# Two transformer blocks with pooling, several attention branches and RMS norms

A Trainium2 kernel in Tile, and a series of changes to it. Each change is traced through the code, then its result is given.

The kernel runs two blocks over 1024 tokens of width 1024, splitting float32 operands into high and low `F32R` parts so that a product becomes three matmuls on TensorE. A build-time scheduler, `Flow`, steps Python generators called lanes: among lanes whose events are due it takes the one with the lowest priority number, and so fixes the order in which instructions are emitted. `stream_lane` works through a list of projection items, each with weights in `R.W` slots and parts in `R.pp` slots, while other lanes do scores, transposes, value products, norms and gates. Rings such as `R.W`, `R.S`, `R.O` and `R.T` model tile slots at build time; Tile adds the semaphores and gives out the real slots. Results pass between stages through DRAM tensors such as `mix_d`, `ag_d`, `d_d` and `mg_d`.

## The inputs

The reference program's inputs, by name, type and shape:

~~~text
x: float32 [1, 1024, 1024]
w_in: float32 [1, 1024, 2304]
pool_w: float32 [1, 4, 128, 128]
pool_scale: float32 [1, 512]
attn_sinks: float32 [1, 8]
w_out: float32 [1, 1024, 1024]
norm_pre: float32 [1, 1024]
norm_post: float32 [1, 1024]
positions_2: int32 [1, 1024]
attn_norm_g_2: float32 [1, 1024]
w_in_2: float32 [1, 1024, 8096]
b_gate_2: float32 [1, 2048]
mla_q_norm_g_2: float32 [1, 256]
mla_kv_norm_g_2: float32 [1, 128]
w_uq_2: float32 [1, 256, 768]
w_ukv_2: float32 [1, 128, 1024]
w_o_mla_2: float32 [1, 512, 1024]
w_o_dil_2: float32 [1, 512, 1024]
w_out_2: float32 [1, 1024, 1024]
final_norm_g_2: float32 [1024]
~~~

## The kernel

This version passes the check below. Parts that the changes do not touch are left out, as marked.

~~~python
from contextlib import ExitStack
import concourse.bass as bass
import concourse.tile as tile
from concourse import mybir
from concourse._compat import with_exitstack
F32 = mybir.dt.float32
F32R = mybir.dt.float32r
I32 = mybir.dt.int32
AF = mybir.ActivationFunctionType
ALU = mybir.AluOpType
PSUM = bass.MemoryType.PSUM
S = 1024
D = 1024
EPS = 1e-6
KT = 8
C_D1 = 0
C_W = 256
C_M2 = 640
C_IC = 768
C_FREQ = 832
C_ID = 833
C_N = 961
BIG = 1e30
# ... lines 24 to 57 left out
):
# ... lines 59 to 61 left out
    pool = lambda name, bufs, **k: ctx.enter_context(tc.tile_pool(name=name, bufs=bufs, **k))
# ... lines 63 to 75 left out
    def share_banks(s, o, t):
        nonlocal psS, psO, psT
        banks.close()
        psS = banks.enter_context(tc.tile_pool(name="psS", bufs=s, space=PSUM))
        psO = banks.enter_context(tc.tile_pool(name="psO", bufs=o, space=PSUM))
        if t:
            psT = banks.enter_context(tc.tile_pool(name="psT", bufs=t, space=PSUM))
    share_banks(2, 2, 2)
    first = ExitStack()
    xp = first.enter_context(tc.tile_pool(name="xp", bufs=1, side="right"))
    x0 = [xp.tile([128, D], F32, name=f"x{t}") for t in range(4)]
    x0 += [cp.tile([128, D], F32, tag="c", name=f"x{t}") for t in range(4, 8)]
    cc = cst.tile([128, C_ID], F32, name="cc")
    nc.sync.dma_start(x0[0], x[0:128, :])
    idt = cst.tile([128, 128], F32, name="idt")
    nc.sync.dma_start(idt, consts[:, C_ID:C_ID + 128])
    ident = idt
    mhalf = cst.tile([128, 4], F32, name="mhalf")
    nc.gpsimd.memset(mhalf, -0.5)
    def C(name="c", dt=F32):
        return cp.tile([128, 1024], dt, tag="c", name=name)
    def sub_lo(eng, lo, src, hi):
        eng.tensor_tensor(out=lo, in0=src, in1=hi.bitcast(F32), op=ALU.subtract)
    def raw_w():
        return wraw_p.tile([128, KT, 128], F32, tag="wraw", name="wraw")
    def split_w(raw, kt=KT, n=128):
        wh = wts.tile([128, KT, 128], F32R, tag="whi", name="whi")[:, :kt, :n]
        wl = wts.tile([128, KT, 128], F32R, tag="wlo", name="wlo")[:, :kt, :n]
# ... lines 104 to 116 left out
    def tokens(half):
        return slice(512 * half, 512 * half + 512)
    def proj_half(w, h, half, kt=KT, ps=None):
        if ps is None:
            ps = pp.tile([128, 512], F32, tag="pp", name="pp")
# ... lines 122 to 124 left out
    def bcast(src, n, name):
        t = C(name)
        nc.sync.dma_start(t[:, :n], src.partition_broadcast(128))
        return t
    def rstd_of(ss, n):
        shape = list(ss.shape)
        ms = sm.tile(shape, F32, tag="ms", name="ms")
        nc.vector.tensor_scalar(out=ms, in0=ss, scalar1=1.0 / n, scalar2=EPS, op0=ALU.mult, op1=ALU.add)
        rs = sm.tile(shape, F32, tag="rs", name="rs")
        nc.gpsimd.tensor_tensor(out=rs, in0=ms, in1=mhalf[:, :shape[1]], op=ALU.pow)
        return rs
    def new_H():
        return (hp.tile([128, KT, S], F32R, tag="H", name="Hh"), hp.tile([128, KT, S], F32R, tag="H", name="Hl"))
    def flat(ap):
        return ap.rearrange("p a b -> p (a b)")
    class Ev:
        def __init__(self, t=None):
            self.t = t
    class Max:
        def __init__(self, *evs):
            self.evs = evs
        @property
        def t(self):
            ts = [e.t for e in self.evs]
            return None if None in ts else max(ts)
    class Of:
        def __init__(self, f):
            self.f = f
        @property
        def t(self):
            return self.f()
    class Ring:
        def __init__(self, n):
            self.q = [Ev(0.0) for _ in range(n)]
        @property
        def t(self):
            return min((e.t for e in self.q if e.t is not None), default=None)
        def free(self):
            return sum(e.t is not None for e in self.q)
        def take(self):
            i = min((e.t, i) for i, e in enumerate(self.q) if e.t is not None)[1]
            self.q[i] = Ev()
            return self.q[i]
    class Flow:
        HOP, SLACK = 0.15, 0.7
        def __init__(self):
            self.now, self.lanes, self.idle = 0.0, [], []
            self.busy = dict(a=[], v=[], g=[])
# ... lines 173 to 187 left out
        def chain(self, *ops, at=None):
            t = self.now + 0.2 if at is None else at
            for e, us in ops:
                t = self.op(e, us, t + self.HOP) if e in self.busy else t + us
            return t
        def load(self, us=4.0):
            return Ev(self.chain(("a", 1.05), ("v", 1.3), at=self.now + us))
        def add(self, gen, prio):
            lane = [prio, gen, ()]
            self.step(lane)
            if lane[2] is not None:
                self.lanes.append(lane)
                self.lanes.sort(key=lambda l: l[0])
            return lane
        def step(self, lane):
            lane[2] = next(lane[1], None)
        def run(self, *until):
            while any(l[2] is not None for l in until):
                best = None
                for lane in self.lanes:
                    ts = [e.t for e in lane[2]]
                    if None in ts:
                        continue
                    at = max(ts, default=0.0)
                    at += self.SLACK if at > 0.0 else 0.0
                    if at <= self.now:
                        best = (self.now, lane)
                        break
                    if best is None or at < best[0]:
                        best = (at, lane)
                if best is None:
                    raise RuntimeError("nothing can go on: " + ", ".join(f"{l[0]} {l[1].__name__} {l[1].gi_frame.f_lineno} {[e.t for e in l[2]]}" for l in self.lanes))
                at, lane = best
                if at > self.now:
                    self.idle.append((self.now, at))
                    self.now = at
                self.step(lane)
                if lane[2] is None:
                    self.lanes.remove(lane)
    F = Flow()
    class R:
        pp, W = Ring(2), Ring(3)
        kept = 0
    class Item:
        def __init__(self, loads, parts, done=None):
            self.loads, self.parts, self.done, self.w = loads, parts, done, None
    class Work(list):
        @property
        def t(self):
            return 0.0 if self else None
    stream = Work()
    def load_item(it):
        it.w, it.ready, it.slots = [], [], []
        for f in it.loads:
            it.slots.append(R.W.take())
            it.w.append(f())
            it.ready.append(F.load())
    def ahead():
        for it in stream:
            if it.w is None:
                if len(it.loads) + R.kept > R.W.free():
                    return
                load_item(it)
    def stream_lane():
        while True:
            yield (stream,)
            it = stream[0]
            if it.w is None:
                yield (Of(lambda: 0.0 if R.W.free() >= len(it.loads) + R.kept else None),)
                load_item(it)
            stream.pop(0)
            ahead()
            for (n, rhs, evac, need) in it.parts:
                yield (R.pp, it.ready[n]) + tuple(need)
                slot = R.pp.take()
                ps = pp.tile([128, 512], F32, tag="pp", name="pp")
                yield from paced(ps, [((it.w[n][0][:, k], it.w[n][1][:, k]), r) for k, r in enumerate(rhs) if r])
                slot.t = evac(ps)
            for s in it.slots:
                s.t = F.now
            if it.done:
                it.done()
            ahead()
    pace = [None]
    allowed = Of(lambda: 0.0 if pace[0] is None or pace[0] >= 1 else None)
    def paced(ps, pairs):
        for _ in mm3_lane(ps, pairs):
            yield (allowed,)
            if pace[0] is not None:
                pace[0] -= 1
    def mm3_lane(ps, pairs, cols=512):
        n = len(pairs)
        for i, ((lh, ll), (rh, rl)) in enumerate(pairs):
            if i:
                yield ()
# ... lines 283 to 286 left out
    def rhs_of(h, half, kt=KT):
        c = tokens(half)
        return [(h[0][:, k, c], h[1][:, k, c]) for k in range(kt)]
    def at(us):
        return Ev(F.now + us)
    def once(f, *need):
        yield need
        f()
    class Head:
        def __init__(self, smm, v, tiles, keys, mask, begin, dest, ready, vready, init=None, fill=(), after=None, end=None, scale=0.125):
            self.__dict__.update(locals())
            self.P = []
            self.Pev, self.Pfree = [Ev(), Ev()], [None, None]
            self.sdone, self.vdone = Ev(), Ev()
            self.groups, width = [], 513
            self.last, self.until = {}, {}
            for c, qs in enumerate(keys):
                w = 128 * len(qs)
                if width + w > 512:
                    self.groups.append([])
                    width = 0
                self.groups[-1].append(c)
                width += w
                for (i, _) in qs:
                    self.last[i // 4] = (c, i)
                    self.until[i // 4] = len(self.groups) - 1
            self.parts = [None] * len(self.groups)
            self.gev = [Ev() for _ in self.groups]
            self.gslot = [None] * len(self.groups)
    def score_lane(heads):
        for hd in heads:
            yield (hd.ready[0],)
            hd.begin(hd)
            nm = sm.tile([128, 8], F32, tag="nm", name="nm")
            for half in range(2):
                yield (R.P, hd.ready[half])
                hd.Pfree[half] = R.P.take()
                P = P_p.tile([128, 4, 256], F32, tag="P", name="P")
# ... lines 325 to 328 left out
                for j in range(2):
                    yield (R.S,)
                    slot = R.S.take()
                    ps = psS.tile([128, 2, 256], F32, tag="s", name="pss")
# ... lines 333 to 356 left out
    def turn_lane(heads):
        for hd in heads:
            for n, group in enumerate(hd.groups):
# ... lines 360 to 362 left out
                ps = psT.tile([128, 512], F32, tag="t", name="pst")
                ph = pt_p.tile([128, 512], F32R, tag="ph", name="ph")
                pl = pt_p.tile([128, 512], F32R, tag="pl", name="pl")
# ... lines 366 to 378 left out
    def value_lane(heads):
        for hd in heads:
            o, slots, opened = [None, None], [None, None], set()
            for n in range(len(hd.groups)):
                yield (hd.gev[n], hd.vready)
                for (c, ph, pl, cols) in hd.parts[n]:
# ... lines 385 to 390 left out
                    for (i, x, w) in runs:
                        b = i // 4
                        if o[b] is None:
                            yield (R.O,)
                            slots[b] = R.O.take()
                            o[b] = psO.tile([128, 512], F32, tag="o", name="pso")
                        q0 = 128 * (i % 4)
                        for part in (ph, pl):
                            nc.tensor.matmul(
                                o[b][:, q0:q0 + 128 * w], hd.v(c), part[:, cols + 128 * x:cols + 128 * (x + w)],
                                start=b not in opened, stop=(part is pl and hd.last[b] == (c, i + w - 1)),
                                skip_group_check=True)
                            opened.add(b)
                        F.mm(2, 128 * w)
                    for b in range(2):
                        if hd.last[b][0] == c:
                            t = ot_p.tile([128, 512], F32, tag="ot", name="ot")[0:64]
                            nc.scalar.copy(t, o[b][64:128])
                            hd.dest(hd, b, o[b][0:64], t)
                            slots[b].t = hd.vdone.t = F.chain(("a", 0.6), ("v", 0.9))
                hd.gslot[n].t = F.now
            if hd.end:
                hd.end(hd)
    def V_lane(vt, v, ready, done):
        for a in range(2):
            yield (R.T, ready)
            slot = R.T.take()
            ps = psT.tile([128, 4, 2, 64], F32, tag="t", name="pst")
            for j in range(4):
# ... lines 420 to 425 left out
            slot.t = F.chain(("a", 0.6), ("v", 0.7))
        done.t = slot.t
    cs_d = tc.dram_tile([3, 32, S], F32, name="cs_d")
    def rope_tables():
        ts = [C("rp").rearrange("p (a b) -> p a b", a=4) for _ in range(3)]
        free = [t[:, i] for t in ts for i in range(4)]
        pi = free.pop().bitcast(I32)
        for c in range(4):
            nc.sync.dma_start(pi[32 * c:32 * c + 32], positions[0, 256 * c:256 * c + 256].partition_broadcast(32))
        a, a2, p, r, f = (free.pop() for _ in range(5))
        a1 = free.pop()
        V = nc.vector
        V.tensor_copy(out=a, in_=pi)
# ... lines 439 to 445 left out
        MAGIC = 1.5 * 2.0 ** 23
# ... lines 447 to 457 left out
        TWO_PI = 6.283185307179586
# ... lines 459 to 473 left out
    def norm_lane(xt, gain, H, t, need, done):
        yield (need,)
        ss = sm.tile([128, 1], F32, tag="ss", name="ss")
        xn = P_p.tile([128, 1024], F32, tag="P", name="xn")
# ... lines 478 to 482 left out
        for a in range(2):
            yield (ready, R.T)
            slot = R.T.take()
            ps = psT.tile([128, 4, 128], F32, tag="t", name="pst")
# ... lines 487 to 499 left out
    O_U, O_G, O_Q, O_K, O_V, O_AG = 0, 512, 1024, 1536, 1664, 1792
    def w1(o, j):
        return lambda: load_w(w_in[:, o + 128 * j:o + 128 * j + 128])
    npre = bcast(norm_pre[0], D, "npre")
# ... lines 504 to 512 left out
    scl = cst.tile([128, 4], F32, name="scl")
    nc.sync.dma_start(scl, pool_scale[0].rearrange("(g p) -> p g", p=128), allow_slow_non_contiguous=True)
    nc.vector.tensor_scalar(out=scl, in0=scl, scalar1=0.5, scalar2=None, op0=ALU.mult)
    def wake(n):
        ps = psO.tile([128, 4, 128], F32, tag="o", name="wake")
# ... lines 518 to 521 left out
    h1 = [Ev() for _ in range(8)]
    H1h = [Max(*h1[:4]), Max(*h1[4:])]
    first_lanes = [F.add(norm_lane(x0[t], npre, H1, t, Ev(7.5 + 2.9 * t), h1[t]), 0.1 * t) for t in range(8)]
    def first_wake():
        for t in range(4):
            yield (h1[t],)
            if t < 3:
                wake(4)
    F.add(first_wake(), 0.05)
    a1_pools = ExitStack()
    a1 = a1_pools.enter_context(tc.tile_pool(name="a1", bufs=1))
    a1q = a1_pools.enter_context(tc.tile_pool(name="a1q", bufs=3))
    ks = [a1.tile([128, 2, S], F32R, name=f"ks{i}") for i in range(2)]
    v1 = a1.tile([128, 8, 2, 2, 64], F32R, name="v1")
# ... lines 536 to 539 left out
    vev = Ev()
    aev = [Ev() for _ in range(4)]
    def k_evac(half):
        def f(ps):
            c = tokens(half)
            for i in range(2):
                r, z = slice(64 * i, 64 * i + 64), slice(64 - 64 * i, 128 - 64 * i)
                nc.scalar.copy(ks[i][r, 0, c], ps[r])
                sub_lo(nc.vector, ks[i][r, 1, c], ps[r], ks[i][r, 0, c])
                nc.sync.dma_start(ks[i][z, :, c].bitcast(F32), ks[i][r, :, c].bitcast(F32))
            t = F.chain(("a", 0.6), ("a", 0.6), ("v", 0.7))
            kev[half].t = t + 3.0
            return t
        return f
    def v_evac(half):
        def f(ps):
            nc.scalar.copy(vt1[:, tokens(half)], ps)
            t = F.chain(("a", 0.6))
            if half:
                F.add(V_lane(vt1, v1, Ev(t), vev), 4)
            return t
        return f
    def q_evac(j, half):
        def f(ps):
            if not half:
                qst[j] = [a1q.tile([128, S], F32R, tag="qs", name="qs") for _ in range(2)]
            c = tokens(half)
            for i in range(2):
                r, z = slice(64 * i, 64 * i + 64), slice(64 - 64 * i, 128 - 64 * i)
                nc.scalar.copy(qst[j][i][r, c], ps[r])
                sub_lo(nc.vector, qst[j][i][z, c], ps[r], qst[j][i][r, c])
            qev[j][half].t = t = F.chain(("a", 0.6), ("v", 0.7), ("a", 0.6), ("v", 0.7))
            return t
        return f
    def kept(n):
        def f():
            return split_w(raws[n])
        return f
    def part(n, half, evac, *need, H=None, evs=None):
        return (n, rhs_of(H or H1, half), evac, ((evs or H1h)[half],) + need)
    stream.append(Item([kept(0), kept(1), w1(O_Q, 0)],
                       [part(n, half, e) for half in range(2)
                        for n, e in enumerate((k_evac(half), v_evac(half), q_evac(0, half)))]))
    sink = cst.tile([128, 8], F32, name="sink")
    nc.sync.dma_start(sink, attn_sinks[0].partition_broadcast(128))
    sink8 = cst.tile([128, 8], F32, name="sink8")
    bm = a1.tile([128, 8, 256], F32, name="bm")
# ... lines 587 to 596 left out
    def make_head(h):
# ... lines 598 to 601 left out
        def begin(hd):
            hd.m = sm.tile([128, 8], F32, tag="m", name="m")
            hd.den = sm.tile([128, 8], F32, tag="den", name="den")
        def normalise(hd, P, nm, half, t):
            h4 = slice(4 * half, 4 * half + 4)
            es = sm.tile([128, 4], F32, tag="es", name="es")
# ... lines 608 to 610 left out
            rd = sm.tile([128, 4], F32, tag="rd", name="rd")
# ... lines 612 to 617 left out
        def dest(hd, b, top, bottom):
            if mixed1[j] is None:
                mixed1[j] = a1m.tile([128, S], F32, tag="mixed", name="mixed")
            nc.vector.tensor_tensor(out=mixed1[j][64 * i:64 * i + 64, tokens(b)], in0=top, in1=bottom, op=ALU.add)
        def end(hd):
            if i:
                F.add(once(lambda: gated(j), aev[j]), 3)
# ... lines 625 to 633 left out
    def ag_evac(j, half):
        def f(ps):
            if not half:
                gate1[j] = a1m.tile([128, S], F32, tag="ag", name="ag")
            t = silu2_half(gate1[j], ps, half)
            if half:
                aev[j].t = t
            return t
        return f
    pool_u, pool_ev = {}, [Ev() for _ in range(4)]
    def u_evac(g, half):
        def f(ps):
            if not half:
                pool_u[g] = C("u")
            nc.scalar.copy(pool_u[g][:, tokens(half)], ps)
            t = F.chain(("a", 0.6))
            if half:
                pool_a(g)
            return t
        return f
    def pool_a(g):
# ... lines 655 to 665 left out
        e = sm.tile([128, 16], F32, tag="e", name="e")
        nc.gpsimd.tensor_tensor(out=e, in0=s[:, :16], in1=cc[:, C_IC + 16 * g:C_IC + 16 * g + 16], op=ALU.mult)
        nc.vector.scalar_tensor_tensor(out=s, in0=s, scalar=1.0 / win, in1=u, op0=ALU.mult, op1=ALU.subtract)
        nc.vector.tensor_tensor(out=s[:, :16], in0=e, in1=u[:, :16], op=ALU.subtract)
        spare = lambda n: P_p.tile([128, S], F32R, tag="P", name=n)
        ph = spare("poolh") if g > 1 else C("poolh", F32R)
        pl = spare("pooll") if g > 1 else C("pooll", F32R)
        nc.scalar.copy(ph, s)
        sub_lo(nc.vector, pl, s, ph)
        pool_u[g] = (ph, pl)
        pool_ev[g].t = F.chain(*[("v" if g >= 2 else "g", 1.6)] * (g + 1), ("v", 1.3), ("a", 1.05), ("v", 1.25))
    pool_w2 = {}
    def load_pool_w(gs):
        n = len(gs)
        raw = ot_p.tile([128, 512], F32, tag="ot", name="pwr")[:, :128 * n]
        nc.sync.dma_start(raw.rearrange("p (g n) -> p g n", n=128), pool_w[0, gs[0]:gs[0] + n].rearrange("g p n -> p g n"))
        wh = pt_p.tile([128, 512], F32R, tag="ph", name="pwh")[:, :128 * n]
        wl = pt_p.tile([128, 512], F32R, tag="pl", name="pwl")[:, :128 * n]
        nc.scalar.copy(wh, raw)
        sub_lo(nc.vector, wl, raw, wh)
        R.pt.take().t = F.now
        for i, g in enumerate(gs):
            pool_w2[g] = [t[:, 128 * i:128 * i + 128] for t in (wh, wl)]
    def map0():
        raw = raw_w()[:, :1]
        nc.sync.dma_start(raw[:, 0], pool_w[0, 0])
        w = split_w(raw, 1)
        pool_w2[0] = [t[:, 0] for t in w]
        return w
    pg = {}
    def pg_evac(g, half):
        def f(ps):
            if not half:
                pg[g] = C("pg")
            t = silu2_half(pg[g], ps, half)
            F.add(map_lane(g, half, Ev(t)), 6)
            mixev[half].append(Ev())
            mix_slot[g, half] = mixev[half][-1]
            return t
        return f
    mix_slot = {}
    def map_lane(g, half, ready):
        yield (ready, pool_ev[g], R.S)
        slot = R.S.take()
        c = tokens(half)
        ps = psS.tile([128, 512], F32, tag="s", name="pss")
        ph, pl = pool_u[g]
        mm3(ps, [(pool_w2[g], (ph[:, c], pl[:, c]))])
        F.mm(3)
        gt = pg[g]
# ... lines 716 to 718 left out
        mix_slot[g, half].t = slot.t + 2.2
    def pair_item(w, evac, H=None, evs=None):
        return Item([w], [part(0, half, evac(half), H=H, evs=evs) for half in range(2)])
    for j in range(4):
        if j:
            stream.append(pair_item(w1(O_Q, j), lambda half, j=j: q_evac(j, half)))
        stream.append(pair_item(w1(O_AG, j), lambda half, j=j: ag_evac(j, half)))
        if j in (0, 2):
            stream.append(pair_item(w1(O_U, j // 2), lambda half, j=j: u_evac(j // 2, half)))
        if j == 1:
            stream.append(Item([w1(O_G, 0), map0], [part(0, half, pg_evac(0, half)) for half in range(2)]))
    heads1 = [make_head(h) for h in range(8)]
    F.add(stream_lane(), 50)
    F.run(*first_lanes)
    first.close()
    a1m = a1_pools.enter_context(tc.tile_pool(name="a1m", bufs=2))
    F.add(once(rope_tables, aev[0]), 40)
    lanes = [F.add(score_lane(heads1), 8), F.add(turn_lane(heads1), 6), F.add(value_lane(heads1), 5)]
    for g in (3, 2):
        stream.append(pair_item(w1(O_U, g), lambda half, g=g: u_evac(g, half)))
    F.run(*lanes)
    F.run(*[l for l in F.lanes if l[0] == 3])
    a1_pools.close()
    H2 = new_H()
    y_pools = ExitStack()
    wo_p = y_pools.enter_context(tc.tile_pool(name="wo", bufs=1))
    wo = [wo_p.tile([128, KT, D], F32R, name=f"wo{i}") for i in range(2)]
    def load_cols(dst, src, n):
# ... lines 747 to 750 left out
        sub_lo(nc.vector, dst[1][:, :, c], raw, dst[0][:, :, c])
        return F.load()
    load_pool_w([1, 2, 3])
    stream.append(Item([w1(O_G, g) for g in (1, 2, 3)],
                       [part(n, half, pg_evac(1 + n, half)) for half in range(2) for n in range(3)]))
    woev = [Ev() for _ in range(8)]
    def wo_lane():
        for n in range(8):
            woev[n].t = load_cols(wo, w_out, n).t
            yield (at(2.8),)
# ... lines 761 to 764 left out
    H2h = [Max(*h2[:4]), Max(*h2[4:])]
    def token_loads(src, ready, dst):
        for t in range(8):
            yield (ready(t), R.W)
            slot = R.W.take()
            dst.append((load_w(src[:, 128 * t:128 * t + 128]), slot, F.load(5.0)))
    class Nth:
        def __init__(self, l, n):
            self.l, self.n = l, n
        @property
        def t(self):
            return self.l[self.n][2].t if len(self.l) > self.n else None
    def mix_ready(t):
        def f():
            m = mixev[t // 4]
            return Max(*m).t if len(m) == 8 else None
        return Of(f)
    def pair_banks(t):
        ring, p, tag = ((R.S, psS, "s"), (R.O, psO, "o"))[t % 2]
        return Of(lambda: Max(*ring.q).t), ring, p, tag
    mixw = []
    def y_lane(t):
        free, ring, p, tag = pair_banks(t)
        yield (Nth(mixw, t), free) + tuple(woev)
        if t == 7:
            late_items()
        mx, wslot, _ = mixw[t]
        xt = C("xt")
        nc.sync.dma_start(xt, x[128 * t:128 * t + 128, :])
        slots = [ring.take(), ring.take()]
        ys = [p.tile([128, 512], F32, tag=tag, name="y") for _ in range(2)]
        ss = sm.tile([128, 2], F32, tag="ss2", name="ss2")
        y = C("y")
        for n in range(2):
            c = tokens(n)
            yield from mm3_lane(ys[n], [((mx[0][:, k], mx[1][:, k]), (wo[0][:, k, c], wo[1][:, k, c])) for k in range(KT)])
            nc.scalar.activation(out=y[:, c], in_=ys[n], func=AF.Square, accum_out=ss[:, n:n + 1])
        wslot.t = F.now
        nc.vector.tensor_tensor(out=ss[:, 0:1], in0=ss[:, 0:1], in1=ss[:, 1:2], op=ALU.add)
        rs = rstd_of(ss[:, 0:1], D)
        for n in range(2):
            c = tokens(n)
            nc.vector.scalar_tensor_tensor(out=y[:, c], in0=ys[n], scalar=rs, in1=npost[:, c], op0=ALU.mult, op1=ALU.mult)
        slots[0].t = slots[1].t = F.chain(("a", 0.6), ("v", 0.3), ("g", 0.6), ("v", 0.75), ("v", 0.75))
        nc.vector.tensor_tensor(out=y, in0=y, in1=xt, op=ALU.add)
        nc.sync.dma_start(out[128 * t:128 * t + 128, :] if stop == "x1" else x1_d[128 * t:128 * t + 128, :], y)
        last = F.add(norm_lane(y, ang, H2, t, Ev(F.chain(("v", 1.2), at=slots[0].t)), h2[t]), 1)
        if t < 7:
            yield from y_lane(t + 1)
        else:
            y_end.append(last)
    y_end = []
    F.add(token_loads(mix_d, mix_ready, mixw), 2)
    O_C, O_Z, O_QD, O_KD, O_VD, O_ZD, O_GM, O_GD = 0, 416, 928, 2464, 4000, 5536, 6048, 7072
# ... lines 819 to 821 left out
    a_d = tc.dram_tile([512, S], F32, name="a_d")
    ag_d = tc.dram_tile([512, S], F32, name="ag_d")
    den_d = tc.dram_tile([2, 8, S], F32, name="den_d")
    rd_d = tc.dram_tile([8, S], F32, name="rd_d")
# ... lines 826 to 830 left out
    def w2(o, j):
        return lambda: load_w(W2[:, o + 128 * j:o + 128 * j + 128])
    bgate = cst.tile([128, 16], F32, name="bgate")
    nc.sync.dma_start(bgate, b_gate[0].rearrange("(j p) -> p j", p=128), allow_slow_non_contiguous=True)
    nc.vector.tensor_scalar(out=bgate, in0=bgate, scalar1=0.5, scalar2=None, op0=ALU.mult)
    def to_rows(dst, j, evac):
        box, done = [], Ev()
        def f(half):
            def g(ps):
                if not half:
                    box.append(C("g"))
                t = evac(box[0], ps, half)
                if half:
                    nc.sync.dma_start(dst[128 * j:128 * j + 128, :], box[0])
                    done.t = t + 2.5
                return t
            return g
        return f, done
    def gate_half(j):
        def f(g, ps, half):
            nc.scalar.activation(out=g[:, tokens(half)], in_=ps, func=AF.Tanh, scale=0.5, bias=bgate[:, j:j + 1])
            return F.chain(("a", 0.7))
# ... lines 853 to 862 left out
    RES = (1, 4, 16)
# ... lines 864 to 869 left out
    def late_items():
        stream.append(Item([w2(O_ZD, j) for j in range(2)],
                           [part(j, half, zz[j][0](half), H=H2, evs=H2h) for half in range(2) for j in range(2)]))
        ahead()
    yl = F.add(y_lane(0), 5)
    F.run(yl)
    F.run(*y_end)
    y_pools.close()
    if stop == "x1":
# ... lines 879 to 886 left out
    dt1 = sc.enter_context(tc.tile_pool(name="dilt", bufs=1))
    dq = sc.enter_context(tc.tile_pool(name="dilq", bufs=3))
    dp = sc.enter_context(tc.tile_pool(name="dil", bufs=2))
    cosT = dt1.tile([128, S], F32, name="cosT")
    sinT = dt1.tile([128, S], F32, name="sinT")
# ... lines 892 to 909 left out
    class Unit:
        def __init__(self, j, g):
            self.j, self.g = j, g
            self.kev, self.qev, self.vev = Ev(), Ev(), Ev()
            self.og = None
            self.heads = [self.head(i) for i in range(2)]
        def head(self, i):
# ... lines 917 to 921 left out
            def begin(hd):
                if self.j not in sts:
                    sts[self.j] = dp.tile([128, 2, 3, 2, 8], F32, tag="st", name="st")
                hd.m, hd.den = sts[self.j][:, 0, self.g, i], sts[self.j][:, 1, self.g, i]
            def dest(hd, b, top, bottom):
                if self.og is None:
                    self.og = dp.tile([128, S], F32, tag="og", name="og", bufs=1)
# ... lines 929 to 959 left out
        def q_evac(self):
            box = []
            def f(half):
                def g(ps):
                    e = self.roped(box, ps, half)
                    if half:
                        a = box[0]
                        self.qs = [dq.tile([128, S], F32R, tag="qs", name="qs") for i in range(2)]
                        for i in range(2):
                            r, z = slice(64 * i, 64 * i + 64), slice(64 - 64 * i, 128 - 64 * i)
                            nc.scalar.copy(grouped(self.qs[i][r], self.g), perm(a[r], self.g))
                            sub_lo(nc.vector, grouped(self.qs[i][z], self.g), perm(a[r], self.g), grouped(self.qs[i][r], self.g))
                        self.qev.t = F.chain(("a", 1.7), ("v", 2.0), ("v", 2.0), at=box[1])
                    return e
                return g
            return f
        def k_evac(self):
            box = []
            def f(half):
                def g(ps):
                    e = self.roped(box, ps, half)
                    if half:
                        a = box[0]
                        hi, lo = C("kh", F32R), C("kl", F32R)
                        self.kh = [dq.tile([128, S], F32R, tag="kh", name="khd") for i in range(2)]
                        self.kl = [dq.tile([128, S], F32R, tag="kl", name="kld") for i in range(2)]
                        nc.scalar.copy(grouped(hi, self.g), perm(a, self.g))
                        sub_lo(nc.vector, grouped(lo, self.g), perm(a, self.g), grouped(hi, self.g))
                        for i in range(2):
                            for (part, dup) in ((hi, self.kh[i]), (lo, self.kl[i])):
                                for z in range(2):
                                    nc.sync.dma_start(dup[64 * z:64 * z + 64].bitcast(F32), part[64 * i:64 * i + 64].bitcast(F32))
                        self.kev.t = F.chain(("a", 1.7), ("v", 1.8), at=box[1]) + 3.0
                    return e
                return g
            return f
        def v_evac(self):
            box = []
            def f(half):
                def h(ps):
                    if not half:
                        box.append(C("vt"))
                    vt, g = box[0], self.g
                    if g:
                        m = 512 // RES[g]
                        nc.scalar.copy(grouped(vt, g)[:, :, m * half:m * half + m], perm(ps, g))
                    elif half == 0:
                        nc.scalar.copy(vt[:, 64:576], ps)
                    else:
                        nc.scalar.copy(vt[:, 576:1024], ps[:, :448])
                        nc.scalar.copy(vt[:, 0:64], ps[:, 448:512])
                    e = F.chain(("a", 0.7))
                    if half:
                        self.v = dp.tile([128, 8, 2, 2, 64], F32R, tag="v", name="v")
                        F.add(V_lane(vt, self.v, Ev(e), self.vev), 4)
                    return e
                return h
# ... lines 1017 to 1027 left out
    def st_lane(j, ready):
# ... lines 1029 to 1031 left out
        ps = psT.tile([128, 128], F32, tag="t", name="pst")
        nc.tensor.transpose(ps[0:96], st.rearrange("p a g h i -> p (a g h i)"), ident)
        F.mm(1, 128)
        sT = ot_p.tile([128, 512], F32, tag="ot", name="sT")[0:96, 0:128]
# ... lines 1036 to 1039 left out
    def merge_lane(j, slot):
# ... lines 1041 to 1054 left out
        M = cx[0:16, 768:896]
# ... lines 1056 to 1101 left out
    qtab, ktab, krT, gc = (P_p.tile([128, 1024], F32, tag="P", name=n) for n in ("qtab", "ktab", "krT", "gc"))
# ... lines 1103 to 1108 left out
    def ps_s():
        return psS.tile([128, 512], F32, tag="s", name="pss")
    MSC = 96 ** -0.5
# ... lines 1112 to 1115 left out
    ct_p = s2.enter_context(tc.tile_pool(name="ct", bufs=1))
    cT = [ct_p.tile([128, 3, S], F32R, name=f"cT{i}") for i in range(2)]
    s3 = ExitStack()
    wc_p = s3.enter_context(tc.tile_pool(name="wc", bufs=1, side="right"))
    wc = [wc_p.tile([128, KT, 416], F32R, name=f"wc{i}") for i in range(2)]
# ... lines 1121 to 1130 left out
    def c_lane():
        yield (at(11.0),)
        for t in range(8):
# ... lines 1134 to 1138 left out
            cn = ot_p.tile([128, 512], F32, tag="ot", name="cn")
            ss = sm.tile([128, 2], F32, tag="ss2", name="ss2")
# ... lines 1141 to 1151 left out
    def ct_lane(t, cn, ready):
# ... lines 1153 to 1155 left out
        pt = psS.tile([128, 4, 128], F32, tag="s", name="pst")
# ... lines 1157 to 1168 left out
    wq_p = s3.enter_context(tc.tile_pool(name="wq", bufs=1, side="right"))
    wq = [wq_p.tile([128, 2, 8, 128], F32R, name=f"wq{i}") for i in range(2)]
# ... lines 1171 to 1187 left out
    def uq_lane():
        yield (at(9.0),)
        for h in range(8):
            q = C("q")
            for half in range(2):
# ... lines 1193 to 1197 left out
                r = ot_p.tile([128, 512], F32, tag="ot", name="qr")
# ... lines 1199 to 1206 left out
    vm_p = sc.enter_context(tc.tile_pool(name="vm", bufs=1, side="right"))
    vm = vm_p.tile([128, 8, 8, 129], F32R, name="vm")
# ... lines 1209 to 1244 left out
    qk_p = sc.enter_context(tc.tile_pool(name="qk", bufs=2))
    ones = cst.tile([128, 1], F32R, name="ones")
# ... lines 1247 to 1252 left out
    def load_qk(h):
        res = []
        for nm in "qk":
# ... lines 1256 to 1262 left out
            hi = qk_p.tile([128, S], F32R, tag=nm + "h", name=nm + "h")
            lo = qk_p.tile([128, S], F32R, tag=nm + "l", name=nm + "l")
# ... lines 1265 to 1267 left out
        mx = sm.tile([128, 2, 8], F32, tag="mx", name="mx")
# ... lines 1269 to 1271 left out
    def max_lane():
        for h in range(8):
            yield (loaded[h],)
            q, k, mx = qks[h]
            for i in range(8):
                for n in range(2):
                    yield (R.S, R.mx)
                    slot, mslot = R.S.take(), R.mx.take()
                    ps = psS.tile([128, 512], F32, tag="s", name="pst")
# ... lines 1281 to 1287 left out
            ps = psS.tile([128, 128], F32, tag="s", name="pst")[0:8]
            nc.tensor.transpose(ps, mx[:, 0], ident)
            F.mm(1, 128)
            t = ot_p.tile([128, 2, 256], F32R, tag="ot", name="mt")[0:8, :, 0:128]
# ... lines 1292 to 1297 left out
    def key_sums(e, h, half, ready):
        yield (ready, R.P)
        Pslot = R.P.take()
        ehl = P_p.tile([128, 2, 512], F32R, tag="P", name="ehl")
# ... lines 1302 to 1306 left out
        ps = psS.tile([128, 512], F32, tag="s", name="psd")[0:1]
# ... lines 1308 to 1311 left out
        d = ot_p.tile([128, 512], F32, tag="ot", name="den")[0:1]
# ... lines 1313 to 1316 left out
    def finish(j):
# ... lines 1318 to 1320 left out
        rd2 = sm.tile([128, 2, 16], F32, tag="rd2", name="rd2", bufs=2)
# ... lines 1322 to 1329 left out
        nc.sync.dma_start(z, z_d[row])
        nc.gpsimd.tensor_tensor(out=a, in0=a, in1=r, op=ALU.mult)
        nc.gpsimd.tensor_tensor(out=a, in0=a, in1=z, op=ALU.mult)
        nc.sync.dma_start(ag_d[row], a)
        ag_ev[j].t = F.chain(("g", 2.7), ("g", 2.7), at=F.now + 8.0) + 2.5
    ag_ev = [Ev() for _ in range(4)]
    MLA_FIRST, MLA_TILES = 3, 12
    R.pl, R.mx = Ring(4), Ring(2)
    def exp_lane():
        for h in range(8):
# ... lines 1340 to 1343 left out
            for half in range(2):
                c = tokens(half)
                acc = None
                for kb in range(8):
# ... lines 1348 to 1350 left out
                    if kb % 2 == 0:
                        Eslot = R.P.take()
                        E = P_p.tile([128, 2, 512], F32R, tag="P", name="E")
# ... lines 1354 to 1360 left out
                    pl = pt_p.tile([128, 512], F32R, tag="ph" if kb % 4 == 3 else "pl", name="pl")
# ... lines 1362 to 1367 left out
                    if kb == 1:
                        acc = pt_p.tile([128, 512], F32, tag="ph", name="acc")
# ... lines 1370 to 1375 left out
    def product_lane():
        for h in range(8):
            for half in range(2):
# ... lines 1379 to 1381 left out
                o = psO.tile([128, 512], F32, tag="o", name="pso")
                o2 = psO.tile([128, 512], F32, tag="o", name="pso2")
# ... lines 1384 to 1392 left out
                t = ot_p.tile([128, 512], F32, tag="ot", name="ot")
                u = ot_p.tile([128, 512], F32, tag="ot", name="ou")
# ... lines 1395 to 1402 left out
            if h % 2:
                F.add(once(lambda j=h // 2: finish(j), *den_ev[h - 1], *den_ev[h], *out_ev[h], z_ev[h // 2]), 20)
    pace[0] = 14 * MLA_FIRST
    load_qk(0)
    lanes = [F.add(product_lane(), 5), F.add(exp_lane(), 8), F.add(max_lane(), 7)]
    F.run(*lanes)
    pace[0] = None
    F.run(*[l for l in F.lanes if l[0] in (7, 20)])
    sc.close()
    dr = ctx.enter_context(tc.tile_pool(name="dr", bufs=1))
    def rhs(name):
        return [dr.tile([128, 4, S], F32R, name=f"{name}{i}") for i in range(2)]
    def split_rhs(t, k, raw):
        nc.scalar.copy(t[0][:, k], raw)
        sub_lo(nc.vector, t[1][:, k], raw, t[0][:, k])
        return Ev(F.chain(("a", 1.05), ("v", 1.3), at=F.now + 3.0))
    mg_ev = [[], []]
    def gates(g, j):
# ... lines 1421 to 1426 left out
    gm, gd = {}, {}
    def half_gated(g, ps, half):
        c = tokens(half)
        nc.vector.scalar_tensor_tensor(out=g[:, c], in0=g[:, c], scalar=1.0, in1=ps, op0=ALU.add, op1=ALU.mult)
        return F.chain(("v", 0.7))
    def dil_w(j):
        def f():
            gd[j] = gates(P_p.tile([128, S], F32, tag="P", name="gd"), 8 + j)
            return load_w(cols(w_o_dil, j), kt=4)
        return f
    def mla_w(j):
        def f():
            gm[j] = gates(C("gm"), j)
            w = load_w(cols(w_o_mla, j), kt=4)
            if not wo2:
                wo2.extend(new_H())
            wo2_ev.append(load_cols(wo2, w_out_2[0], j))
            return w
        return f
    def both_w(j):
        def f():
            raw = raw_w()
            for a, w in enumerate((w_o_dil, w_o_mla)):
                nc.sync.dma_start(raw[:, 4 * a:4 * a + 4], cols(w, j).rearrange("(k p) n -> p k n", p=128))
            gd[j] = gates(P_p.tile([128, S], F32, tag="P", name="gd"), 8 + j)
            gm[j] = gates(C("gm"), j)
            w = split_w(raw)
            wo2_ev.append(load_cols(wo2, w_out_2[0], j))
            return w
        return f
    def dil_part(j, half, n=0):
        return (n, rhs_of(dt_, half, 4), lambda ps: half_gated(gd[j], ps, half), (Max(*dt_ev),))
    def mla_evac(j, half):
        def f(ps):
            e = half_gated(gm[j], ps, half)
            c = tokens(half)
            nc.gpsimd.tensor_tensor(out=gm[j][:, c], in0=gd[j][:, c], in1=gm[j][:, c], op=ALU.add)
            nc.sync.dma_start(mg_d[128 * j:128 * j + 128, c], gm[j][:, c])
            mg_ev[half].append(Ev(F.chain(("g", 1.3), at=e) + 2.2))
            return e
        return f
    def mla_part(j, half, n=0):
        return (n, rhs_of(at_, half, 4), mla_evac(j, half), (Of(lambda: Max(*at_ev).t if len(at_ev) == 4 else None),))
    dt_ = rhs("dt")
    at_ev, dt_ev = [], []
    for k in range(4):
        raw = P_p.tile([128, S], F32, tag="P", name="raw")
        nc.sync.dma_start(raw, d_d[128 * k:128 * k + 128, :])
        dt_ev.append(split_rhs(dt_, k, raw))
    at_ = rhs("at")
    def at_lane():
        for k in range(4):
            yield (ag_ev[k],)
            raw = C("raw")
            nc.sync.dma_start(raw, ag_d[128 * k:128 * k + 128])
            at_ev.append(split_rhs(at_, k, raw))
    F.add(at_lane(), 12)
    EARLY = 4
    for j in range(EARLY):
        stream.append(Item([dil_w(j)], [dil_part(j, half) for half in range(2)]))
    for j in range(EARLY):
        stream.append(Item([mla_w(j)], [mla_part(j, half) for half in range(2)]))
    for group in ((4,), (5, 6, 7)):
        both = []
        for half in range(2):
            for n, j in enumerate(group):
                both.append(dil_part(j, half, n=n))
                (_, r, e, need) = mla_part(j, half, n=n)
                both.append((n, [None] * 4 + r, e, need))
        stream.append(Item([both_w(j) for j in group], both))
    fin = bcast(final_norm_g, D, "fin")
    mgw = []
    F.add(token_loads(mg_d, lambda t: Of(lambda: Max(*mg_ev[t // 4]).t if len(mg_ev[t // 4]) == 8 else None), mgw), 2)
    def out_lane():
        for t in range(8):
            free, ring, p, tag = pair_banks(t)
            yield (Nth(mgw, t), free) + tuple(wo2_ev)
            mx, wslot, _ = mgw[t]
            x1 = C("x1")
            nc.sync.dma_start(x1, x1_d[128 * t:128 * t + 128, :])
            ss = sm.tile([128, 2], F32, tag="ss2", name="ss2")
            y = C("y")
            for n in range(2):
                c = tokens(n)
                slot = ring.take()
                ps = p.tile([128, 512], F32, tag=tag, name="y")
                yield from mm3_lane(ps, [((mx[0][:, k], mx[1][:, k]), (wo2[0][:, k, c], wo2[1][:, k, c])) for k in range(KT)])
                nc.vector.scalar_tensor_tensor(out=x1[:, c], in0=ps, scalar=0.25, in1=x1[:, c], op0=ALU.mult, op1=ALU.add)
                nc.scalar.activation(out=y[:, c], in_=x1[:, c], func=AF.Square, accum_out=ss[:, n:n + 1])
                slot.t = F.chain(("v", 0.7))
            wslot.t = F.now
            nc.vector.tensor_tensor(out=ss[:, 0:1], in0=ss[:, 0:1], in1=ss[:, 1:2], op=ALU.add)
            rs = rstd_of(ss[:, 0:1], D)
            for n in range(2):
                c = tokens(n)
                nc.vector.scalar_tensor_tensor(out=y[:, c], in0=x1[:, c], scalar=rs, in1=fin[:, c], op0=ALU.mult, op1=ALU.mult)
                nc.sync.dma_start(out[128 * t:128 * t + 128, c], y[:, c])
    F.run(F.add(out_lane(), 20))
_INS = ['x', 'w_in', 'pool_w', 'pool_scale', 'attn_sinks', 'w_out', 'norm_pre', 'norm_post', 'positions_2',
        'attn_norm_g_2', 'w_in_2', 'b_gate_2', 'mla_q_norm_g_2', 'mla_kv_norm_g_2', 'w_uq_2', 'w_ukv_2',
        'w_o_mla_2', 'w_o_dil_2', 'w_out_2', 'final_norm_g_2']
_OUTS = [((1, 1024, 1024), 'float32')]
def kernel(**inputs):
# ... lines 1530 to 1536 left out
    for name in _INS:
        a = _np.ascontiguousarray(inputs[name])
        arrays[f"in_{name}_dram"] = a
        args.append(nc.dram_tensor(f"in_{name}_dram", a.shape, _mybir.dt.from_np(a.dtype), kind="ExternalInput").ap())
    a = constants()
    arrays["in_consts_dram"] = a
    args.append(nc.dram_tensor("in_consts_dram", a.shape, _mybir.dt.from_np(a.dtype), kind="ExternalInput").ap())
    for i, (shape, dtype) in enumerate(_OUTS):
        dt = _mybir.dt.from_np(_np.dtype(dtype))
        args.append(nc.dram_tensor(f"out_{i}_dram", shape, dt, kind="ExternalOutput").ap())
# ... lines 1547 to 1552 left out
~~~

## The check

Each version is built for the chip and then run in the instruction-level simulator with its race detector on. The run must end, and the outputs must be finite and agree with the reference within bounds. A version can fail by a data race (a PSUM bank conflict among them), a semaphore race, a deadlock, NaN or inf, wrong values, a read of memory that it has not written, or a refusal by the build. The simulator fills memory that was never written with NaN and refuses most reads of bytes that still belong to an earlier tile. Tile gives a tile its slot at its first write; tiles of one tag take their slots in the order in which the code first writes them, while other ready work may be reordered; a deadlock over slots is found when the kernel is built.

## Change 1, to the kernel above

~~~diff
--- before.py
+++ after.py
@@ -224,50 +224,47 @@
                 self.step(lane)
                 if lane[2] is None:
                     self.lanes.remove(lane)
+                self.between()
     F = Flow()
     class R:
         pp, W = Ring(2), Ring(3)
         kept = 0
     class Item:
-        def __init__(self, loads, parts, done=None):
-            self.loads, self.parts, self.done, self.w = loads, parts, done, None
+        def __init__(self, loads, parts):
+            self.loads, self.parts = loads, parts
+            self.w, self.ready, self.slots = [], [], []
     class Work(list):
         @property
         def t(self):
             return 0.0 if self else None
     stream = Work()
-    def load_item(it):
-        it.w, it.ready, it.slots = [], [], []
-        for f in it.loads:
-            it.slots.append(R.W.take())
-            it.w.append(f())
-            it.ready.append(F.load())
+    current = []
     def ahead():
-        for it in stream:
-            if it.w is None:
-                if len(it.loads) + R.kept > R.W.free():
+        for it in current + stream:
+            while len(it.w) < len(it.loads):
+                if R.W.free() <= R.kept:
                     return
-                load_item(it)
+                it.slots.append(R.W.take())
+                it.w.append(it.loads[len(it.w)]())
+                it.ready.append(F.load())
+    F.between = ahead
     def stream_lane():
         while True:
             yield (stream,)
-            it = stream[0]
-            if it.w is None:
-                yield (Of(lambda: 0.0 if R.W.free() >= len(it.loads) + R.kept else None),)
-                load_item(it)
-            stream.pop(0)
-            ahead()
-            for (n, rhs, evac, need) in it.parts:
-                yield (R.pp, it.ready[n]) + tuple(need)
+            it = stream.pop(0)
+            current[:] = [it]
+            for i, (n, rhs, evac, need) in enumerate(it.parts):
+                yield (R.pp, Of(lambda: it.ready[n].t if n < len(it.ready) else None)) + tuple(need)
                 slot = R.pp.take()
                 ps = pp.tile([128, 512], F32, tag="pp", name="pp")
                 yield from paced(ps, [((it.w[n][0][:, k], it.w[n][1][:, k]), r) for k, r in enumerate(rhs) if r])
                 slot.t = evac(ps)
+                for m in {p[0] for p in it.parts[:i + 1]} - {p[0] for p in it.parts[i + 1:]}:
+                    if it.slots[m].t is None:
+                        it.slots[m].t = F.now
             for s in it.slots:
-                s.t = F.now
-            if it.done:
-                it.done()
-            ahead()
+                if s.t is None:
+                    s.t = F.now
     pace = [None]
     allowed = Of(lambda: 0.0 if pace[0] is None or pace[0] >= 1 else None)
     def paced(ps, pairs):
@@ -870,7 +867,6 @@
     def late_items():
         stream.append(Item([w2(O_ZD, j) for j in range(2)],
                            [part(j, half, zz[j][0](half), H=H2, evs=H2h) for half in range(2) for j in range(2)]))
-        ahead()
     yl = F.add(y_lane(0), 5)
     F.run(yl)
     F.run(*y_end)
@@ -1333,7 +1329,7 @@
         nc.sync.dma_start(ag_d[row], a)
         ag_ev[j].t = F.chain(("g", 2.7), ("g", 2.7), at=F.now + 8.0) + 2.5
     ag_ev = [Ev() for _ in range(4)]
-    MLA_FIRST, MLA_TILES = 3, 12
+    MLA_FIRST, MLA_TILES = 3, 8
     R.pl, R.mx = Ring(4), Ring(2)
     def exp_lane():
         for h in range(8):
@@ -1407,7 +1403,6 @@
     lanes = [F.add(product_lane(), 5), F.add(exp_lane(), 8), F.add(max_lane(), 7)]
     F.run(*lanes)
     pace[0] = None
-    F.run(*[l for l in F.lanes if l[0] in (7, 20)])
     sc.close()
     dr = ctx.enter_context(tc.tile_pool(name="dr", bufs=1))
     def rhs(name):
~~~

The change loads weights one at a time from `ahead`, now called after every lane step, frees each `R.W` slot after its weight's last part, lowers `MLA_TILES` to 8, and drops the drain before `sc.close()`. Two things are to be checked: whether `R.W` slots taken singly always leave enough for `current` and `token_loads`, and whether every row of `d_d` is written before the `raw` loads read it.

`R.W` is `Ring(3)`, and the item with `w1(O_G, g)` for g = 1, 2, 3 fills it. Its six parts run half 0, then half 1. The inner loop now frees weight 0 after the fourth part, with two parts on `H1` to come, and `token_loads` at priority 2 takes that slot. Nobody starves.

`F.load(5.0)` plus two `SLACK` waits make token 0 usable 9.05 µs later at the earliest. Two parts are 48 products of 512 columns: 10.4 µs at the 216 ns of the Trainium skill's TensorE page, a warm bf16 figure taken here for `F32R`, and the products of `map_lane` at 6 come on top. `y_lane` at 5 overtakes `stream_lane` at 50 inside the last part, and token 1 follows.

Token 0's `norm_lane` fills both `psT` tiles; its copies write `H2`. Two `H` pairs (128 KiB), `wo` (64) and three `whi`/`wlo` pairs (24) exceed 208 KiB, so `H2` waits for `H1`. Token 1's transposes wait for `psT`, and the last `H1` products stand behind them on TensorE: a circle.

The `raw` loads of `d_d` come far later, so the build stops before they matter.

Verdict: it deadlocks.

Result: the version deadlocked.

~~~text
DeadlockException: Deadlock detected!
Tile Hh_2463 (needed by I-2896, InstTensorCopy from kernel.py::489) is waiting for a slot of tag 'H' of pool 'hp' (bufs=2); all of that tag's slots are held by Hh_120, Hl_121.
Tile pst_2984 (needed by I-2985, InstMatmult from kernel.py::486) is waiting for a slot of tag 't' of pool 'psT' (bufs=2); all of that tag's slots are held by pst_2891, pst_2898.
If the tiles on a line above must be live at the same time, raise bufs= for their tag or give some of them another tag.
  line 1542, in kernel: with _tile.TileContext(nc, schedule_with_timeline_sim=True) as tc:
~~~

## Change 2, to the kernel above

~~~diff
--- before.py
+++ after.py
@@ -809,8 +809,10 @@
         nc.vector.tensor_tensor(out=y, in0=y, in1=xt, op=ALU.add)
         nc.sync.dma_start(out[128 * t:128 * t + 128, :] if stop == "x1" else x1_d[128 * t:128 * t + 128, :], y)
         last = F.add(norm_lane(y, ang, H2, t, Ev(F.chain(("v", 1.2), at=slots[0].t)), h2[t]), 1)
-        if t < 7:
+        if t < 6:
             yield from y_lane(t + 1)
+        elif t == 6:
+            y_end.append(F.add(y_lane(7), 5))
         else:
             y_end.append(last)
     y_end = []
@@ -870,9 +872,8 @@
     def late_items():
         stream.append(Item([w2(O_ZD, j) for j in range(2)],
                            [part(j, half, zz[j][0](half), H=H2, evs=H2h) for half in range(2) for j in range(2)]))
-        ahead()
-    yl = F.add(y_lane(0), 5)
-    F.run(yl)
+    F.run(F.add(y_lane(0), 55))
+    F.run(*y_end)
     F.run(*y_end)
     y_pools.close()
     if stop == "x1":
~~~

The change runs `y_lane(0)` at priority 55, makes `y_lane(7)` a separate lane at 5 recorded in `y_end`, runs `y_end` twice, and removes `ahead()` from `late_items`. Two things are to be checked: whether `y_lane`, now behind `stream_lane`, always obtains its `R.W` loads and `psS`/`psO` banks, and whether `y_lane(7)` and its `norm_lane` are both complete before `y_pools.close()`.

`token_loads` runs at priority 2, ahead of both lanes, and takes one of three `R.W` slots per token. The `O_G` item holds all three until its last part, so every `H1` product is emitted before `y_lane(0)` leads to a write of `H2`. The next append in the printed lines is in `late_items`, which `y_lane(7)` calls once `Nth(mixw, 7)` is ready; all eight token loads have their slots by then. Until that point the empty `stream` has `t` None, so priority 55 gets its turns. Without `ahead()`, `stream_lane` wakes on `(stream,)` and loads the two weights itself. Even tokens use `psS`, odd ones `psO`, and each token sets `slots[0].t = slots[1].t` after its reads.

The step of token 6 adds `y_lane(7)` at 5, appends it to `y_end` and ends the first `F.run`. The first `F.run(*y_end)` unpacks that one lane, which appends `last` while it runs. The second call unpacks both and runs `norm_lane` to its end. All products on `wo` are emitted before `y_pools.close()`.

Verdict: it passes the check.

Result: the version passed the check.

## Change 3, to the kernel above

~~~diff
--- before.py
+++ after.py
@@ -1454,46 +1454,47 @@
             wo2_ev.append(load_cols(wo2, w_out_2[0], j))
             return w
         return f
-    def dil_part(j, half, n=0):
-        return (n, rhs_of(dt_, half, 4), lambda ps: half_gated(gd[j], ps, half), (Max(*dt_ev),))
-    def mla_evac(j, half):
+    def mla_part(j, half, n=0):
+        return (n, rhs_of(at_, half, 4), lambda ps: half_gated(gm[j], ps, half), (Max(*at_ev),))
+    def dil_evac(j, half):
         def f(ps):
-            e = half_gated(gm[j], ps, half)
+            e = half_gated(gd[j], ps, half)
             c = tokens(half)
-            nc.gpsimd.tensor_tensor(out=gm[j][:, c], in0=gd[j][:, c], in1=gm[j][:, c], op=ALU.add)
-            nc.sync.dma_start(mg_d[128 * j:128 * j + 128, c], gm[j][:, c])
+            nc.gpsimd.tensor_tensor(out=gd[j][:, c], in0=gm[j][:, c], in1=gd[j][:, c], op=ALU.add)
+            nc.sync.dma_start(mg_d[128 * j:128 * j + 128, c], gd[j][:, c])
             mg_ev[half].append(Ev(F.chain(("g", 1.3), at=e) + 2.2))
             return e
         return f
-    def mla_part(j, half, n=0):
-        return (n, rhs_of(at_, half, 4), mla_evac(j, half), (Of(lambda: Max(*at_ev).t if len(at_ev) == 4 else None),))
-    dt_ = rhs("dt")
+    def dil_part(j, half, n=0):
+        return (n, rhs_of(dt_, half, 4), dil_evac(j, half), (Of(lambda: Max(*dt_ev).t if dt_ev else None),))
+    at_ = rhs("at")
     at_ev, dt_ev = [], []
     for k in range(4):
         raw = P_p.tile([128, S], F32, tag="P", name="raw")
-        nc.sync.dma_start(raw, d_d[128 * k:128 * k + 128, :])
-        dt_ev.append(split_rhs(dt_, k, raw))
-    at_ = rhs("at")
-    def at_lane():
+        nc.sync.dma_start(raw, ag_d[128 * k:128 * k + 128])
+        at_ev.append(split_rhs(at_, k, raw))
+    dt_ = rhs("dt")
+    def dt_lane():
         for k in range(4):
-            yield (ag_ev[k],)
+            yield (merged[k],)
             raw = C("raw")
-            nc.sync.dma_start(raw, ag_d[128 * k:128 * k + 128])
-            at_ev.append(split_rhs(at_, k, raw))
-    F.add(at_lane(), 12)
+            nc.sync.dma_start(raw, d_d[128 * k:128 * k + 128, :])
+            e = split_rhs(dt_, k, raw)
+        dt_ev.append(e)
+    F.add(dt_lane(), 12)
     EARLY = 4
     for j in range(EARLY):
+        stream.append(Item([mla_w(j)], [mla_part(j, half) for half in range(2)]))
+    for j in range(EARLY):
         stream.append(Item([dil_w(j)], [dil_part(j, half) for half in range(2)]))
-    for j in range(EARLY):
-        stream.append(Item([mla_w(j)], [mla_part(j, half) for half in range(2)]))
     for group in ((4,), (5, 6, 7)):
-        both = []
+        ps_ = []
         for half in range(2):
             for n, j in enumerate(group):
-                both.append(dil_part(j, half, n=n))
-                (_, r, e, need) = mla_part(j, half, n=n)
-                both.append((n, [None] * 4 + r, e, need))
-        stream.append(Item([both_w(j) for j in group], both))
+                ps_.append(mla_part(j, half, n=n))
+                (_, r, e, need) = dil_part(j, half, n=n)
+                ps_.append((n, [None] * 4 + r, e, need))
+        stream.append(Item([both_w(j) for j in group], ps_))
     fin = bcast(final_norm_g, D, "fin")
     mgw = []
     F.add(token_loads(mg_d, lambda t: Of(lambda: Max(*mg_ev[t // 4]).t if len(mg_ev[t // 4]) == 8 else None), mgw), 2)
~~~

The change puts the `w_o_mla` products before the `w_o_dil` products, moves the final add and store into `dil_evac`, and loads `ag_d` directly and `d_d` through `dt_lane`. Two things are to be checked: whether the `gm` tiles can keep their `C` slots until `dil_evac` reads them, and whether each half of `raw` in `both_w` holds the weights that `mla_part` and `dil_part` multiply.

`mla_w(j)` makes `gm[j]` with `C("gm")`, and `dil_evac(j, half)` reads it last. Four `mla_w` items precede the four `dil_w` items, so `gm[0]` to `gm[3]` and `fin` are five `C` tiles alive together. The kernel already keeps at least five: `npost`, `ang` and `pg[1]` with `poolh` and `pooll` of group 1. Each `raw` of `dt_lane` is released by the two reads in `split_rhs` and needs no `gm`. The `gm` tiles reach the add intact.

`both_w` is unchanged: `enumerate((w_o_dil, w_o_mla))` puts `w_o_dil` in `raw[:, 0:4]` and `w_o_mla` in `raw[:, 4:8]`. `stream_lane` pairs `it.w[n][0][:, k]` with `rhs[k]`. The new list gives `mla_part` as it stands, so `at_` meets k = 0 to 3, the `w_o_dil` rows. It gives `dil_part` as `[None] * 4 + r`, so `dt_` meets k = 4 to 7, the `w_o_mla` rows.

Both halves have four chunks, so no shape objects. Items j = 0 to 3 load their own weights and are right; for j = 4 to 7, rows 512 to 1023 of `mg_d` are wrong. `out_lane` contracts over all 1024 rows, so the error reaches every output column.

Verdict: it gives wrong values.

Result: the version gave wrong values.

~~~text
output 0 (1, 1024, 1024): relative error 9.983e-01 (under 2e-2 is asked for); farthest at (0, 544, 846): -4.114717960357666 for 9.69067096710205
~~~
